# A change to a kernel

A Trainium2 kernel in Tile for eight cores. Each change is traced through the code before it is run; then its result is given, and at the end why.

## The inputs

From the reference program:

~~~python
D_MODEL = 1024
BATCH = 1
SEQ = 1024
DEPTH = 1
FOX_HEADS = 8
FOX_HEAD_DIM = 64
FOX_WIDTH = FOX_HEADS * FOX_HEAD_DIM
Q_BLOCK = 128
GLA_HEADS = 4
GLA_KEY_DIM = 64
GLA_VAL_DIM = 128
GLA_K_WIDTH = GLA_HEADS * GLA_KEY_DIM
GLA_V_WIDTH = GLA_HEADS * GLA_VAL_DIM
GLA_GATE_RANK = 16
GLA_TAU = 16.0
GLA_CHUNK = 64
POOL_WINDOWS = (2, 4, 8, 16)
POOL_GROUPS = len(POOL_WINDOWS)
POOL_GROUP_DIM = 128
POOL_WIDTH = POOL_GROUPS * POOL_GROUP_DIM
N_BRANCHES = 3
RMS_EPS = 1e-6
IN_SPLITS = (FOX_WIDTH, FOX_WIDTH, FOX_WIDTH, FOX_HEADS,
             GLA_K_WIDTH, GLA_K_WIDTH, GLA_V_WIDTH, GLA_GATE_RANK,
             POOL_WIDTH,
             FOX_WIDTH, GLA_V_WIDTH, POOL_WIDTH,
             N_BRANCHES * D_MODEL)
IN_WIDTH = sum(IN_SPLITS)
kernel_name = 'hybrid_fox_gla_pool_gated_block'
_drawn_inputs = setup_float32
def setup_float32(seed: int = 0) -> dict:
    key = jax.random.key(0)
    ks = jax.random.split(key, 18)
    f32 = jnp.float32
    def nrm(k, shape, std):
        return jax.random.normal(k, shape, f32) * std
    return {
        'x': nrm(ks[0], (BATCH, SEQ, D_MODEL), 1.0),
        'c': nrm(ks[1], (BATCH, D_MODEL), 1.0),
        'w_ada': nrm(ks[2], (DEPTH, D_MODEL, 3 * D_MODEL), 0.5 * D_MODEL ** -0.5),
        'b_ada': nrm(ks[3], (DEPTH, 3 * D_MODEL), 0.01),
        'g_pre': 1.0 + nrm(ks[4], (DEPTH, D_MODEL), 0.1),
        'g_post': 1.0 + nrm(ks[5], (DEPTH, D_MODEL), 0.1),
        'w_in': nrm(ks[6], (DEPTH, D_MODEL, IN_WIDTH), D_MODEL ** -0.5),
        'b_forget': 2.0 + nrm(ks[7], (DEPTH, FOX_HEADS), 0.5),
        'w_gla_gate': nrm(ks[8], (DEPTH, GLA_GATE_RANK, GLA_K_WIDTH), GLA_GATE_RANK ** -0.5),
        'b_gla_gate': nrm(ks[9], (DEPTH, GLA_K_WIDTH), 0.1),
        'g_gla_norm': 1.0 + nrm(ks[10], (DEPTH, GLA_V_WIDTH), 0.1),
        'w_pool': nrm(ks[11], (DEPTH, POOL_GROUPS, POOL_GROUP_DIM, POOL_GROUP_DIM), POOL_GROUP_DIM ** -0.5),
        'pool_scale': 1.0 + nrm(ks[12], (DEPTH, POOL_WIDTH), 0.1),
        'w_br_fox': nrm(ks[13], (DEPTH, FOX_WIDTH, D_MODEL), FOX_WIDTH ** -0.5),
        'w_br_gla': nrm(ks[14], (DEPTH, GLA_V_WIDTH, D_MODEL), GLA_V_WIDTH ** -0.5),
        'w_br_pool': nrm(ks[15], (DEPTH, POOL_WIDTH, D_MODEL), POOL_WIDTH ** -0.5),
        'w_out': nrm(ks[16], (DEPTH, D_MODEL, D_MODEL), D_MODEL ** -0.5),
    }
def setup_float32(seed=0):
    import zlib
    import numpy as np
    out = dict(_drawn_inputs(seed))
    spreads = {}
    factors = {'b_ada': 4.411, 'b_gla_gate': 5.77, 'g_gla_norm': 2.82, 'pool_scale': 3.156}
    for name, (base, spread) in spreads.items():
        noise = np.random.default_rng([zlib.crc32(name.encode()), seed]).standard_normal(out[name].shape)
        drawn = base * np.exp(spread * noise) if base else spread * noise
        out[name] = jnp.asarray(drawn.astype(out[name].dtype))
    for name, factor in factors.items():
        out[name] = (out[name] * factor).astype(out[name].dtype)
    return out
def setup_inputs():
    return {k: jnp.asarray(v).astype(jnp.bfloat16) for k, v in setup_float32(0).items()}
~~~

## The kernel

This version passes the check below.

~~~python
import numpy as np
import ml_dtypes
from contextlib import ExitStack
import concourse.bass as bass
from concourse import mybir
from concourse.libnrt import get_dma_mask_from_physical
from concourse.replica_groups import PhysicalAddress, logical_to_physical_core_id
BF = mybir.dt.bfloat16
F32 = mybir.dt.float32
ACTF = mybir.ActivationFunctionType
ALU = mybir.AluOpType
AX = mybir.AxisListType
GROUPS = [list(range(8))]
HEAD = ("core_a", "core_b")
ALLAX = ("core_a", "core_b", "hbm")
O_FQ, O_FK, O_FV, O_FF = 0, 512, 1024, 1536
O_GQ, O_GK, O_GV, O_LR = 1544, 1800, 2056, 2568
O_PU = 2584
O_ZF, O_ZG, O_ZP = 3096, 3608, 4120
O_M = 4632
def input_shard_spec():
    return {
        "x": (None, ALLAX, None),
        "w_ada": (None, None, ALLAX),
        "b_ada": (None, ALLAX),
        "b_forget": (None, ALLAX),
        "w_gla_gate": (None, None, HEAD),
        "b_gla_gate": (None, HEAD),
        "g_gla_norm": (None, HEAD),
        "w_pool": (None, HEAD, None, "hbm"),
        "pool_scale": (None, ALLAX),
    }
def _consts():
    idx = np.arange(128)
    ident = np.eye(128, dtype=np.float32)
    mask_s = np.where(idx[None, :] > idx[:, None], -1e30, 0.0)
    mask_t = mask_s.T
    tri = (idx[:, None] <= idx[None, :]).astype(np.float32)
    ones = np.ones((128, 128), np.float32)
    sel = np.zeros((128, 3, 128), np.float32)
    for k, r in enumerate((5, 6, 7)):
        sel[r, k, :] = 1.0
    cb = np.concatenate([ident, mask_s, mask_t, tri, ones, sel.reshape(128, 384)], axis=1)
    cf = np.concatenate([tri, ones, ident[:, :8]], axis=1)
    bands = np.zeros((4, 128, 2, 144), np.float32)
    for g, w in enumerate((2, 4, 8, 16)):
        tp = idx[:, None]
        t = np.arange(144)[None, :]
        win = ((t - w < tp) & (tp <= t)).astype(np.float32)
        eye = (tp == t).astype(np.float32)
        bands[g, :, 0] = win / np.minimum(t + 1, w) - eye
        bands[g, :, 1] = win / w - eye
    b16 = ml_dtypes.bfloat16
    return cb.astype(b16), cf.astype(np.float32), bands.reshape(4 * 128, 288).astype(b16)
def kernel(tc, ins, outs):
    nc = tc.nc
    out = outs[0]
    x, w_in = ins["x"], ins["w_in"]
    cb_np, cf_np, band_np = _consts()
    cb_d = nc.inline_tensor(cb_np, name="cb_const")
    cf_d = nc.inline_tensor(cf_np, name="cf_const")
    band_d = nc.inline_tensor(band_np, name="band_const")
    half_d = nc.inline_tensor(np.repeat(np.arange(2, dtype=np.float32), 64).reshape(128, 1), name="half_const")
    ET = mybir.EngineType
    V, A, G = nc.vector, nc.scalar, nc.gpsimd
    with (
        tc.sbuf_pool(name="const", bufs=1) as cp,
        tc.psum_pool(name="psm", bufs=8) as psm,
        ExitStack() as st,
    ):
        st.enter_context(tc.manual_schedule(engines={ET.Activation, ET.DVE, ET.PE, ET.SP, ET.Pool}))
        def small():
            return psm.tile([128, 512], F32, name="small")
        rows = cp.tile([8, 128], BF, name="rows")
        rows2 = cp.tile([11, 128], BF, name="rows2")
        cols = cp.tile([128, 8], BF, name="cols")
        cols2 = cp.tile([128, 11], BF, name="cols2")
        c_col, gpre, bada = cols[:], cols2[:, 0:8], cols2[:, 8:11]
        cb = cp.tile([128, 8 * 128], BF, name="cb")
        ident = cp.tile([128, 128], BF, name="ident")
        cf = cp.tile([128, 264], F32, name="cf")
        band = cp.tile([128, 2, 144], BF, name="band")
        bfor = cp.tile([128, 1], BF, name="bfor")
        bgla = cp.tile([128, 1], BF, name="bgla")
        ggla = cp.tile([128, 1], BF, name="ggla")
        pscale = cp.tile([64, 1], BF, name="pscale")
        wgate = cp.tile([16, 128], BF, name="wgate")
        wpool = cp.tile([128, 64], BF, name="wpool")
        halfc = cp.tile([64, 1], F32, name="halfc")
        ident = ident[:]
        mask_s = cb[:, 128:256]
        mask_t = cb[:, 256:384]
        tri = cb[:, 384:512]
        ones = cb[:, 512:640]
        wh = cp.tile([128, 8, 512], BF, name="wh")
        wn = cp.tile([128, 8, 273], BF, name="wn")
        hT = cp.tile([128, 8, 1024], BF, name="hT")
        hT_own = cp.tile([128, 8, 128], BF, name="hT_own")
        hT_half = cp.tile([128, 8, 512], BF, name="hT_half")
        nat = cp.tile([128, 8, 192], BF, name="nat")
        gvn = cp.tile([128, 4, 128], BF, name="gvn")
        lrn = cp.tile([128, 4, 16], BF, name="lrn")
        lrT = cp.tile([16, 512], BF, name="lrT")
        wbr = cp.tile([128, 3, 4, 1024], BF, name="wbr")
        oga = [cp.tile([128, 4, 128], BF, name=f"oga{b}") for b in range(3)]
        gall = cp.tile([128, 8, 128], BF, name="gall")
        og_src = cp.tile([128, 8, 128], BF, name="og_src")
        sall = cp.tile([64, 8, 128], F32, name="sall")
        macc = cp.tile([128, 8, 128], BF, name="macc")
        x_own = cp.tile([128, 1024], BF, name="x_own")
        wmp = st.enter_context(tc.sbuf_pool(name="wmp", bufs=3, reuse_waits="tile"))
        wp = st.enter_context(tc.sbuf_pool(name="work", bufs=1, reuse_waits="tile"))
        def f4(name):
            return wp.tile([128, 1024], F32, name=name, tag="f4", bufs=4)
        def tmp(name):
            return wp.tile([128, 1024], BF, name=name, tag="tmp", bufs=3)
        def big16(name):
            return wmp.tile([128, 8, 1024], BF, name=name, tag="big16")
        hr = big16("hr")[:].rearrange("p (a b) c -> p a (b c)", a=4).rearrange("p a (r f) -> p a r f", r=8)
        wpu = wp.tile([128, 8, 128], BF, name="wpu", tag="pn", bufs=4)
        wpuT = wp.tile([128, 8, 128], BF, name="wpuT", tag="pn", bufs=4)
        wada = wp.tile([128, 8, 384], BF, name="wada", tag="ada")
        gpost = wp.tile([128, 1024], BF, name="gpost")
        def wcols(dst, off, n):
            nc.sync.dma_start(
                out=dst,
                in_=w_in[0, :, bass.ds(off, n)].rearrange("(k p) c -> p k c", p=128),
                allow_slow_non_contiguous=True,
            )
        nc.sync.dma_start(out=x_own[:], in_=x[0])
        A.dma_start(out=ident, in_=cb_d[:, 0:128])
        G.dma_start(out=rows[0:8, :], in_=ins["c"][0, :].rearrange("(k p) -> k p", p=128))
        nc.sync.dma_start(out=wada[:], in_=ins["w_ada"][0].rearrange("(k p) c -> p k c", p=128))
        G.dma_start(out=rows2[0:8, :], in_=ins["g_pre"][0, :].rearrange("(k p) -> k p", p=128))
        G.dma_start(out=rows2[8:11, :], in_=ins["b_ada"][0, :].rearrange("(s p) -> s p", p=128))
        A.preload_act_table_set("natural_log_exp_and_others")
        eps = cp.tile([128, 1], F32, name="eps")
        wz = cp.tile([128, 512], BF, name="wz")
        modc = cp.tile([128, 8, 3], F32, name="modc")
        G.memset(eps[:], 1e-6)
        V.memset(wz[:], 0.0)
        cc1 = ExitStack()
        cc = cc1.enter_context(tc.collective(replica_groups=GROUPS, shared_outs=[modc[:]] + [hr[:, q] for q in range(4)], sems=5))
        pid = nc.partition_id()
        head = pid // 2
        half = pid % 2
        wcols(wh[:, :, 0:64], O_ZF + pid * 64, 64)
        wcols(wh[:, :, 64:128], O_ZP + pid * 64, 64)
        nc.sync.dma_start(out=wpool[:], in_=ins["w_pool"][0, 0])
        wcols(wpu[:], O_PU + head * 128, 128)
        e_c = cp.tile([128, 8], F32, name="e_c")
        r_c = cp.tile([128, 8], F32, name="r_c")
        sc = cp.tile([128, 8], BF, name="sc")
        mcol = cp.tile([128, 3], F32, name="mcol")
        acol = cp.tile([128, 8], F32, name="acol")
        ssq = cp.tile([128, 2], F32, name="ssq")
        ssq1 = cp.tile([128, 1], F32, name="ssq1")
        rstd = cp.tile([128, 1], F32, name="rstd")
        lnt = cp.tile([128, 1], F32, name="lnt")
        eps4 = cp.tile([128, 1], F32, name="eps4")
        modf = modc[:].rearrange("p r s -> p (r s)")
        def warm(n):
            for k in range(n):
                nc.tensor.matmul(small()[:], wz[:, 0:128], wz[:], start=True, stop=True)
        qa = wp.tile([128, 1024], BF, name="qa")
        ka = wp.tile([128, 1024], BF, name="ka")
        ff = cp.tile([128, 8], F32, name="ff")
        sgn = cp.tile([128, 1], F32, name="sgn")
        zer = cp.tile([128, 8], F32, name="zer")
        lfx = cp.tile([128, 8], F32, name="lfx")
        gsc = cp.tile([128, 1], F32, name="gsc")
        bglaf = cp.tile([128, 1], F32, name="bglaf")
        nbgla = cp.tile([128, 1], F32, name="nbgla")
        bforf = cp.tile([128, 1], F32, name="bforf")
        pscf = cp.tile([64, 1], F32, name="pscf")
        G.memset(sgn[0:64, :], -1.0 / 16)
        G.memset(sgn[64:128, :], 1.0 / 16)
        G.memset(zer[:], 0.0)
        G.memset(lfx[:], 0.0)
        G.memset(eps4[:], 4e-6)
        warm(7)
        junk = f4("junk")
        xn = wp.tile([128, 1024], BF, name="xn", tag="pn", bufs=4)
        xT = [cp.tile([128, 512], BF, name=f"xT{q}") for q in range(2)]
        A.activation(junk[:, 0:512], x_own[:, 0:512], ACTF.Square, accum_out=ssq[:, 0:1])
        V.scalar_tensor_tensor(junk[:, 512:1024], x_own[:, 512:1024], 1.0, x_own[:, 512:1024], ALU.mult, ALU.mult, accum_out=ssq[:, 1:2])
        V.tensor_tensor(ssq1[:], ssq[:, 0:1], ssq[:, 1:2], ALU.add)
        A.activation(lnt[:], ssq1[:], ACTF.Ln, scale=1.0 / 1024, bias=eps[:])
        A.activation(rstd[:], lnt[:], ACTF.Exp, scale=-0.5)
        p_c = psm.tile([128, 8], BF, name="small")
        nc.tensor.transpose(p_c[:], rows[:], ident[0:8, 0:8])
        V.tensor_copy(cols[:], p_c[:])
        A.activation(e_c[:], c_col, ACTF.Exp, scale=-1.0)
        V.tensor_scalar(xn[:], x_own[:], rstd[:], None, ALU.mult)
        p_t = [psm.tile([128, 4, 128], F32, name="small") for q in range(2)]
        for k in range(8):
            nc.tensor.matmul(p_t[k // 4][:, k % 4, :], xn[:, k * 128:(k + 1) * 128], ident, start=True, stop=True)
        V.tensor_copy(xT[0][:], p_t[0][:].rearrange("p k t -> p (k t)"))
        A.copy(xT[1][:], p_t[1][:].rearrange("p k t -> p (k t)"))
        V.tensor_scalar(e_c[:], e_c[:], 1.0, None, ALU.add)
        V.reciprocal(r_c[:], e_c[:])
        V.tensor_tensor(sc[:], r_c[:], c_col, ALU.mult)
        p_c2 = psm.tile([128, 11], BF, name="small")
        nc.tensor.transpose(p_c2[:], rows2[:], ident[0:11, 0:11])
        V.tensor_copy(cols2[:], p_c2[:])
        warm(1)
        psm_mod = small()
        for s in range(3):
            for k in range(8):
                nc.tensor.matmul(psm_mod[:, s:s + 1], wada[:, k, s * 128:(s + 1) * 128], sc[:, k:k + 1], start=(k == 0), stop=(k == 7))
        warm(3)
        V.tensor_tensor(mcol[:], psm_mod[:, 0:3], bada, ALU.add)
        inc = {}
        for q in (0, None, 1, 2, 3):
            if q is None:
                inc[4] = cc.remote_dma_broadcast_einops(modc[:], mcol[:], remote_sem=cc.sems[4], repeat="R p f -> S p R f")
            else:
                inc[q] = cc.remote_dma_broadcast_einops(hr[:, q], xT[q // 2][:, (q % 2) * 256:(q % 2 + 1) * 256], remote_sem=cc.sems[q], repeat="R p f -> S p R f")
        cc.wait_inc(cc.sems[4], inc[4], acquire=[modc[:]])
        for q in range(4):
            cc.wait_inc(cc.sems[q], inc[q], acquire=[hr[:, q]])
        cc1.close()
        cc2 = ExitStack()
        cc = cc2.enter_context(tc.collective(replica_groups=GROUPS, shared_outs=[sall[:], oga[0][:], oga[1][:], gall[:]], sems=4))
        p_w = [psm.tile([128, 4, 128], F32, name="small") for q in range(2)]
        for k in range(8):
            nc.tensor.matmul(p_w[k // 4][:, k % 4, :], wpu[:, k, :], ident, start=True, stop=True)
        V.tensor_copy(wpuT[:, 0:4, :], p_w[0][:])
        A.copy(wpuT[:, 4:8, :], p_w[1][:])
        warm(2)
        p_wp = small()
        for k in range(8):
            nc.tensor.matmul(p_wp[:, k * 64:(k + 1) * 64], wpuT[:, k, :], wpool[:], start=True, stop=True)
        A.copy(wn[:, :, 0:64], p_wp[:].rearrange("p (k c) -> p k c", k=8))
        wcols(wn[:, :, 64:128], O_FV + pid * 64, 64)
        wcols(wn[:, :, 128:129], O_FF + pid, 1)
        wcols(wh[:, :, 128:192], O_FQ + pid * 64, 64)
        wcols(wh[:, :, 192:256], O_FK + pid * 64, 64)
        nc.sync.dma_start(out=bfor[:], in_=ins["b_forget"][:, :].to_broadcast([128, 1]))
        wcols(wn[:, :, 257:273], O_LR, 16)
        wcols(wn[:, :, 129:257], O_GV + head * 128, 128)
        nc.sync.dma_start(out=wgate[:, 0:64], in_=ins["w_gla_gate"][0])
        nc.sync.dma_start(out=wgate[:, 64:128], in_=ins["w_gla_gate"][0])
        nc.sync.dma_start(out=bgla[0:64, :], in_=ins["b_gla_gate"][0, :].unsqueeze(1))
        nc.sync.dma_start(out=bgla[64:128, :], in_=ins["b_gla_gate"][0, :].unsqueeze(1))
        nc.sync.dma_start(out=cf[:], in_=cf_d[:])
        nc.sync.dma_start(out=cb[:], in_=cb_d[:])
        wcols(wh[:, :, 256:320], O_GQ + head * 64, 64)
        wcols(wh[:, :, 320:384], O_GK + head * 64, 64)
        wcols(wh[:, :, 384:512], O_ZG + head * 128, 128)
        landed = []
        scr = cp.tile([1, 32], BF, name="scr")
        def big_load(dst, src, probe):
            n = len(landed)
            if n >= 3:
                nc.sync.dma_start(out=scr[0:1, n:n + 1], in_=landed[n - 3])
            nc.sync.dma_start(out=dst, in_=src)
            landed.append(probe)
        wms = {}
        def load_wm(b):
            wms[b] = big16("wm")
            c0 = O_M + (2, 0, 1)[b] * 1024
            for k in range(0, 8, 2):
                big_load(wms[b][:, k:k + 2, :], w_in[0, k * 128:(k + 2) * 128, c0:c0 + 1024].rearrange("(k p) c -> p k c", p=128), wms[b][0:1, k, 0:1])
        load_wm(0)
        nc.sync.dma_start(out=band[:], in_=band_d[bass.ds(head * 128, 128), :].rearrange("p (a b) -> p a b", a=2))
        nc.sync.dma_start(out=pscale[:], in_=ins["pool_scale"][0, :].unsqueeze(1))
        nc.sync.dma_start(out=ggla[:], in_=ins["g_gla_norm"][0, :].unsqueeze(1))
        nc.sync.dma_start(out=halfc[:], in_=half_d[bass.ds(half * 64, 64), :])
        load_wm(1)
        load_wm(2)
        big_load(gpost[:], ins["g_post"][:, :].to_broadcast([128, 1024]), gpost[0:1, 0:1])
        for b in range(3):
            w = ins[("w_br_pool", "w_br_fox", "w_br_gla")[b]][0].rearrange("(j p) d -> p j d" if b == 2 else "(p j) d -> p j d", j=4)
            for j in range(0, 4, 2):
                big_load(wbr[:, b, j:j + 2], w[:, j:j + 2], wbr[0:1, b, j, 0:1])
        V.scalar_tensor_tensor(acol[:], modf[:, 8:16], 1.0, gpre, ALU.add, ALU.mult)
        for k in range(8):
            src = hr[:, k // 2, :, (k % 2) * 128:(k % 2 + 1) * 128]
            dst = hT[:, k, :].rearrange("p (r t) -> p r t", r=8)
            if k in (3,):
                A.activation(dst, src, ACTF.Identity, scale=acol[:, k:k + 1], bias=modf[:, k:k + 1])
            else:
                V.tensor_scalar(dst, src, acol[:, k:k + 1], modf[:, k:k + 1], ALU.mult, ALU.add)
        gcol = cp.tile([128, 8], BF, name="gcol")
        G.tensor_copy(gcol[:], modf[:, 16:24])
        for k in range(8):
            G.tensor_copy(hT_half[:, k, :], hT[:, k, bass.ds(half * 512, 512)])
        V.tensor_copy(hT_own[:], hT[:, :, bass.ds(pid * 128, 128)])
        G.tensor_copy(bforf[:], bfor[:])
        G.memset(qa[64:96, :], 0.0)
        G.memset(qa[64:66, :], 1.0)
        G.memset(ka[64:96, :], 0.0)
        G.memset(nat[:, :, 128:192], 1.0)
        G.memset(og_src[:], 0.0)
        G.tensor_copy(bglaf[:], bgla[:])
        G.tensor_scalar(nbgla[:], bgla[:], -1.0, None, ALU.mult)
        G.tensor_copy(pscf[:], pscale[:])
        G.tensor_copy(gsc[:], ggla[:])
        def proj(c0, c1, h, src=None):
            ps = small()
            for k in range(8):
                mv = hT[:, k, h * 512:(h + 1) * 512] if src is None else src[:, k, :]
                nc.tensor.matmul(ps[0:c1 - c0, :], wh[:, k, c0:c1], mv, start=(k == 0), stop=(k == 7))
            return ps
        p_z = [small(), small()]
        for k in range(8):
            for h in range(2):
                nc.tensor.matmul(p_z[h][:], wh[:, k, 0:128], hT[:, k, h * 512:(h + 1) * 512], start=(k == 0), stop=(k == 7))
        szp = wp.tile([64, 1024], BF, name="szp")[:]
        szf = wp.tile([64, 1024], BF, name="szf")[:]
        A.preload_act_table_set("silu_and_others")
        for h in range(2):
            A.activation(szp[:, h * 512:(h + 1) * 512], p_z[h][64:128, :], ACTF.Silu)
            A.activation(szf[:, h * 512:(h + 1) * 512], p_z[h][0:64, :], ACTF.Silu)
        A.preload_act_table_set("natural_log_exp_and_others")
        gg = wp.tile([128, 1024], F32, name="gg")
        for h in range(2):
            hs = slice(h * 512, (h + 1) * 512)
            pg = small()
            for k in range(4):
                nc.tensor.matmul(pg[:, k * 128:(k + 1) * 128], gcol[:, 4 * h + k:4 * h + k + 1].to_broadcast([128, 128]), ident, start=True, stop=True)
            V.tensor_copy(gg[:, hs], pg[:])
        def nat_pair(t):
            ps = small()
            for i in range(2):
                for k in range(8):
                    nc.tensor.matmul(ps[:, i * 129:(i + 1) * 129], hT[:, k, (t + i) * 128:(t + i + 1) * 128], wn[:, k, 0:129], start=(k == 0), stop=(k == 7))
            psv = ps[:, 0:258].rearrange("p (i c) -> p i c", i=2)
            V.tensor_copy(ff[:, t:t + 2], psv[:, :, 128])
            A.copy(nat[:, t:t + 2, 0:128], psv[:, :, 0:128])
        def gv_pair(t):
            ps = small()
            for i in range(2):
                for k in range(8):
                    nc.tensor.matmul(ps[:, i * 144:(i + 1) * 144], hT_half[:, k, (t + i) * 128:(t + i + 1) * 128], wn[:, k, 129:273], start=(k == 0), stop=(k == 7))
            psv = ps[:, 0:288].rearrange("p (i c) -> p i c", i=2)
            V.tensor_copy(lrn[:, t:t + 2, :], psv[:, :, 128:144])
            A.copy(gvn[:, t:t + 2, :], psv[:, :, 0:128])
        fill_ps = {}
        tg = wp.tile([128, 3, 8, 128], BF, name="tg", tag="ada")
        def fill_mm(b, q, es=range(4)):
            if 0 in es:
                fill_ps[b, q] = small()
            ps = fill_ps[b, q]
            for e in es:
                col = (q * 4 + e) * 128
                for k in range(8):
                    nc.tensor.matmul(ps[:, e * 128:(e + 1) * 128], wms[b][:, k, col:col + 128], hT_own[:, k, :], start=(k == 0), stop=(k == 7))
        def fill_out(b, q, eng=None):
            dst, src = tg[:, b, q * 4:(q + 1) * 4, :], fill_ps[b, q][:].rearrange("p (a b) -> p a b", a=4)
            if eng is A:
                A.copy(dst, src)
            else:
                V.tensor_copy(dst, src)
        fqk_ps = {}
        def fqk_mm(h, ks):
            if 0 in ks:
                fqk_ps[h] = small()
            for k in ks:
                nc.tensor.matmul(fqk_ps[h][:], wh[:, k, 128:256], hT[:, k, h * 512:(h + 1) * 512], start=(k == 0), stop=(k == 7))
        def fqk(h, ks=range(8)):
            hs = slice(h * 512, (h + 1) * 512)
            fqk_mm(h, ks)
            p_fqk = fqk_ps[h]
            if h == 0:
                V.tensor_scalar(qa[0:64, hs], p_fqk[0:64, :], 0.125, None, ALU.mult)
                V.tensor_copy(ka[0:64, hs], p_fqk[64:128, :])
            else:
                A.mul(qa[0:64, hs], p_fqk[0:64, :], 0.125)
                A.copy(ka[0:64, hs], p_fqk[64:128, :])
        for t in range(0, 8, 2):
            nat_pair(t)
        fa = cp.tile([128, 8], F32, name="fa")
        fm = cp.tile([128, 8], F32, name="fm")
        lf = cp.tile([128, 8], F32, name="lf")
        A.activation(fa[:], ff[:], ACTF.Abs, bias=bforf[:])
        A.activation(fa[:], fa[:], ACTF.Exp, scale=-1.0)
        A.activation(fa[:], fa[:], ACTF.Ln, bias=1.0)
        V.tensor_scalar(fm[:], ff[:], bforf[:], 0.0, ALU.add, ALU.min)
        V.tensor_tensor(lf[:], fm[:], fa[:], ALU.subtract)
        V.tensor_tensor_scan(lfx[:, 1:8], lf[:, 0:7], zer[:, 0:7], 0.0, ALU.add, ALU.add)
        gv_pair(0)
        gv_pair(2)
        p_f = small()
        nc.tensor.matmul(p_f[:, 0:8], cf[:, 0:128], lf[:], start=True, stop=False)
        nc.tensor.matmul(p_f[:, 0:8], cf[:, 128:256], lfx[:], start=False, stop=True)
        fqk_mm(0, range(0, 2))
        hl = cp.tile([128, 8, 2], BF, name="hl")
        V.tensor_scalar(hl[:, :, 0], p_f[:, 0:8], -1.0, None, ALU.mult)
        V.scalar_tensor_tensor(hl[:, :, 1], p_f[:, 0:8], -1.0, hl[:, :, 0], ALU.mult, ALU.subtract)
        p_lr = psm.tile([16, 4, 128], BF, name="small")
        for c in range(4):
            nc.tensor.transpose(p_lr[:, c, :], lrn[:, c, :], ident)
        fqk_mm(0, range(2, 4))
        V.tensor_copy(lrT[:], p_lr[:].rearrange("p c t -> p (c t)"))
        nm = cp.tile([128, 8], F32, name="nm")
        nm2 = cp.tile([128, 4, 2], F32, name="nm2")
        s_ps = {}
        pn = {}
        ptp = {}
        pT = [wp.tile([128, i + 1, 128], BF, name=f"pT{i}") for i in range(8)]
        def s_pass(i):
            w = (i + 1) * 128
            s_ps[i] = []
            for hh, h in enumerate(range(0, w, 512)):
                ps = small()
                e = min(w, h + 512)
                diag = e == w
                nc.tensor.matmul(ps[:, 0:e - h], qa[0:66, i * 128:(i + 1) * 128], ka[0:66, h:e], start=True, stop=not diag, skip_group_check=True)
                if diag:
                    nc.tensor.matmul(ps[:, w - 128 - h:w - h], ident, mask_s, start=False, stop=True, skip_group_check=True)
                s_ps[i].append((ps, h, e))
        def s_max(i):
            for hh, (ps, h, e) in enumerate(s_ps[i]):
                dst = nm[:, i:i + 1] if i < 4 else nm2[:, i - 4, hh:hh + 1]
                V.tensor_reduce(dst, ps[:, 0:e - h], AX.X, ALU.max, negate=True)
            if i >= 4:
                V.tensor_tensor(nm[:, i:i + 1], nm2[:, i - 4, 0:1], nm2[:, i - 4, 1:2], ALU.min)
        def s_exp(i):
            pn[i] = wp.tile([128, 1024], BF, name="pn", tag="pn", bufs=4)
            for ps, h, e in s_ps[i]:
                A.activation(pn[i][:, h:e], ps[:, 0:e - h], ACTF.Exp, bias=nm[:, i:i + 1])
        def p_trans(i):
            ptp[i] = psm.tile([128, 8, 128], BF, name="small")
            for j in range(i + 1):
                nc.tensor.transpose(ptp[i][:, j, :], pn[i][:, j * 128:(j + 1) * 128], ident)
        def p_evac(i, eng=None):
            if eng is A:
                A.copy(pT[i][:], ptp[i][:, 0:i + 1, :])
            else:
                V.tensor_copy(pT[i][:], ptp[i][:, 0:i + 1, :])
        for h in range(2):
            p_hl = small()
            for i in range(4):
                nc.tensor.matmul(p_hl[0:2, i * 128:(i + 1) * 128], hl[:, 4 * h + i, :], ident, start=True, stop=True)
            A.copy(ka[64:66, h * 512:(h + 1) * 512], p_hl[0:2, :])
        p_gl = small()
        nc.tensor.matmul(p_gl[:], wgate[:], lrT[:], start=True, stop=True)
        ga = f4("ga")[:, 0:512]
        gm = f4("gm")[:, 0:512]
        A.activation(ga, p_gl[:], ACTF.Abs, bias=bglaf[:])
        A.activation(gm, p_gl[:], ACTF.Relu, scale=-1.0, bias=nbgla[:])
        A.activation(ga, ga, ACTF.Exp, scale=-1.0)
        A.activation(ga, ga, ACTF.Ln, bias=1.0)
        fqk(0, range(4, 8))
        p_qk = proj(256, 384, 0, hT_half)
        cum = f4("cum")[:, 0:512].rearrange("p (a b) -> p a b", a=4)
        V.tensor_tensor_scan(cum.rearrange("p a b -> p (a b)"), gm, ga, 0.0, ALU.add, ALU.add)
        rel = f4("rel")[:, 0:512].rearrange("p (a b) -> p a b", a=4)
        relf = rel.rearrange("p a b -> p (a b)")
        V.tensor_tensor(rel, cum, cum[:, :, 63:64].to_broadcast([128, 4, 128]), ALU.subtract)
        V.tensor_scalar(relf, relf, -1280.0, 1280.0, ALU.max, ALU.min)
        dif = cp.tile([64, 4, 4], F32, name="dif")
        dec = cp.tile([64, 4, 4], F32, name="dec")
        last = cum[0:64, :, 127]
        mid = cum[0:64, :, 63]
        G.tensor_copy(dif[:, 0, 0:1], cum[0:64, 0, 127:128])
        G.tensor_tensor(dif[:, 0, 1:4], cum[0:64, 1:4, 127], cum[0:64, 0:3, 127], ALU.subtract)
        G.tensor_tensor(dif[:, 1, :], last, mid, ALU.subtract)
        G.tensor_copy(dif[:, 2, 0:1], cum[0:64, 0, 63:64])
        G.tensor_tensor(dif[:, 2, 1:4], cum[0:64, 1:4, 63], cum[0:64, 0:3, 127], ALU.subtract)
        G.tensor_copy(dif[:, 3, :], mid)
        for i in range(4):
            s_pass(i)
            s_max(i)
        A.activation(relf, relf, ACTF.Exp, scale=sgn[:])
        for i in range(2):
            s_exp(i)
        A.activation(dec[:], dif[:], ACTF.Exp, scale=-1.0 / 16)
        qq = wp.tile([64, 512], BF, name="qq")
        kk = wp.tile([64, 512], BF, name="kk")
        V.tensor_tensor(kk[:], p_qk[64:128, :], relf[64:128, :], ALU.mult)
        fqk(1)
        V.scalar_tensor_tensor(qq[:], p_qk[0:64, :], 0.125, relf[0:64, :], ALU.mult, ALU.mult)
        for i in range(2, 4):
            s_exp(i)
        p_zg = proj(384, 512, 0, hT_half)
        zgr = wp.tile([128, 512], BF, name="zgr")
        A.copy(zgr[:], p_zg[:])
        p_kt = psm.tile([128, 4, 64], BF, name="small")
        for c in range(4):
            nc.tensor.transpose(p_kt[:, c, :], kk[:, c * 128:(c + 1) * 128], cb[0:64, 0:64])
        kkn = wp.tile([128, 4, 64], BF, name="kkn")
        V.tensor_copy(kkn[:], p_kt[:])
        for i in range(2):
            p_trans(i)
            p_evac(i)
        s_pass(4)
        s_max(4)
        s_exp(4)
        for i in range(2, 4):
            p_trans(i)
            p_evac(i)
        s_pass(5)
        s_max(5)
        s_exp(5)
        p_u = small()
        for c in range(4):
            nc.tensor.matmul(p_u[0:64, c * 128:(c + 1) * 128], kkn[:, c, :], gvn[:, c, :], start=True, stop=True)
        fill_mm(0, 0, (0, 1))
        p_trans(4)
        s_pass(6)
        ub = f4("ub")[0:64, 0:512].rearrange("p (a b) -> p a b", a=4)
        V.tensor_tensor(ub, p_u[0:64, :].rearrange("p (a b) -> p a b", a=4), dec[:, 1, :].unsqueeze(2).to_broadcast([64, 4, 128]), ALU.mult)
        s_max(6)
        p_evac(4)
        op_s = tmp("op_s")[0:64, :]
        for h in range(2):
            p_d = small()
            for i in range(4 * h, 4 * h + 4):
                o = (i % 4) * 128
                nc.tensor.matmul(p_d[0:64, o:o + 128], nat[:, i, 0:64], band[:, min(i, 1), 0:128], start=(o == 0), stop=True, skip_group_check=True)
                if i:
                    nc.tensor.matmul(p_d[0:64, o:o + 16], nat[:, i - 1, 0:64], band[:, min(i - 1, 1), 128:144], start=False, stop=True, skip_group_check=True)
            A.activation(op_s[:, h * 512:(h + 1) * 512], p_d[0:64, :], ACTF.Identity, scale=pscf[:])
        s_exp(6)
        fill_mm(0, 0, (2, 3))
        fill_out(0, 0, A)
        p_trans(5)
        s_pass(7)
        s_max(7)
        s_exp(7)
        for c in range(1, 4):
            V.scalar_tensor_tensor(ub[:, c, :], ub[:, c - 1, :], dec[:, 0, c:c + 1], ub[:, c, :], ALU.mult, ALU.add)
        inc_s = cc.remote_dma_broadcast_einops(sall[:], ub[:, 3, :], remote_sem=cc.sems[3], repeat="R p f -> S p R f")
        p_evac(5)
        p_sc = small()
        for c in range(4):
            nc.tensor.matmul(p_sc[:, c * 128:(c + 1) * 128], kk[:, c * 128:(c + 1) * 128], qq[:, c * 128:(c + 1) * 128], start=True, stop=True)
        p_trans(6)
        p_evac(6)
        rl = f4("rl")
        rl0 = f4("rl0")[0:64, :]
        ft1 = tmp("ft1")[0:64, :]
        def pv(h):
            hs = slice(h * 512, (h + 1) * 512)
            p_pv = small()
            for i in range(4 * h, 4 * h + 4):
                o = (i % 4) * 128
                for j in range(i + 1):
                    nc.tensor.matmul(p_pv[:, o:o + 128], nat[:, j, 64:192], pT[i][:, j, :], start=(j == 0), stop=(j == i))
            A.activation(rl[64:128, hs], p_pv[64:128, :], ACTF.Ln)
            A.activation(rl0[:, hs], rl[64:128, hs], ACTF.Exp, scale=-1.0)
            return p_pv
        def pv_out(h, p_pv):
            hs = slice(h * 512, (h + 1) * 512)
            V.tensor_tensor(ft1[:, hs], p_pv[0:64, :], rl0[:, hs], ALU.mult)
        p_pv0 = pv(0)
        p_trans(7)
        p_evac(7)
        scm = tmp("scm")[:, 0:512].rearrange("p (a b) -> p a b", a=4)
        V.tensor_tensor(scm, p_sc[:].rearrange("p (a b) -> p a b", a=4), tri.unsqueeze(1).to_broadcast([128, 4, 128]), ALU.mult)
        sb = wp.tile([64, 3, 128], BF, name="sb")
        V.tensor_tensor(sb[:], ub[:, 0:3, :], dec[:, 2, 1:4].unsqueeze(2).to_broadcast([64, 3, 128]), ALU.mult)
        V.tensor_tensor(szp, op_s, szp, ALU.mult)
        pat = dict(rearrange="R (p j) (S t) -> S (R p) j t", sizes={"j": 4, "t": 128})
        inc_p = cc.remote_dma_broadcast_einops(oga[0][:], szp, remote_sem=cc.sems[0], **pat)
        cc.wait_inc(cc.sems[3], inc_s, acquire=[sall[:]])
        G.tensor_tensor(gg[:], gg[:], gpost[:], ALU.mult)
        sin = cp.tile([64, 1, 128], F32, name="sin")
        sin3 = wp.tile([64, 4, 128], BF, name="sin3")
        V.tensor_scalar(sin[:], sall[:, bass.ds(head * 2, 1), :], halfc[:], None, ALU.mult)
        V.tensor_tensor(sin3[:], sin[:].to_broadcast([64, 4, 128]), dec[:, 3, :].unsqueeze(2).to_broadcast([64, 4, 128]), ALU.mult)
        pv_out(0, p_pv0)
        fill_mm(0, 1)
        wout = big16("wout")
        for h in range(2):
            for k in range(0, 8, 4):
                big_load(wout[:, k:k + 4, h * 512:(h + 1) * 512], ins["w_out"][0, k * 128:(k + 4) * 128, h * 512:(h + 1) * 512].rearrange("(k p) d -> p k d", p=128), wout[0:1, k, h * 512:h * 512 + 1])
        fill_out(0, 1)
        pv_out(1, pv(1))
        V.tensor_tensor(szf, ft1, szf, ALU.mult)
        inc_f = cc.remote_dma_broadcast_einops(oga[1][:], szf, remote_sem=cc.sems[1], **pat)
        p_og = small()
        for c in range(4):
            nc.tensor.matmul(p_og[:, c * 128:(c + 1) * 128], gvn[:, c, :], scm[:, c, :], start=(c == 0), stop=False, skip_group_check=True)
        for c in range(1, 4):
            nc.tensor.matmul(p_og[:, c * 128:(c + 1) * 128], sb[:, c - 1, :], qq[:, c * 128:(c + 1) * 128], start=False, stop=False, skip_group_check=True)
        for c in range(4):
            nc.tensor.matmul(p_og[:, c * 128:(c + 1) * 128], sin3[:, c, :], qq[:, c * 128:(c + 1) * 128], start=False, stop=True, skip_group_check=True)
        osq = tmp("osq")[:, 0:512]
        grs = f4("grs")[:, 0:512]
        gt1 = tmp("gt1")[:, 0:512]
        A.activation(osq, p_og[:], ACTF.Square)
        fill_mm(1, 0)
        fill_out(1, 0)
        p_ss = small()
        nc.tensor.matmul(p_ss[:], ones, osq, start=True, stop=True)
        A.activation(grs, p_ss[:], ACTF.Ln, scale=1.0 / 128, bias=eps[:])
        A.activation(grs, grs, ACTF.Exp, scale=-0.5)
        V.scalar_tensor_tensor(gt1, p_og[:], gsc[:], grs, ALU.mult, ALU.mult)
        fill_mm(1, 1)
        fill_out(1, 1)
        A.preload_act_table_set("silu_and_others")
        A.activation(zgr[:], zgr[:], ACTF.Silu)
        V.tensor_tensor(og_src[:, bass.ds(half * 4, 4), :], gt1.rearrange("p (c t) -> p c t", c=4), zgr[:].rearrange("p (c t) -> p c t", c=4), ALU.mult)
        inc_g = cc.remote_dma_broadcast_einops(gall[:], og_src[:].rearrange("p s t -> p (s t)"), remote_sem=cc.sems[2], rearrange="R p (S t) -> S p R t", sizes={"t": 128})
        cc.wait_inc(cc.sems[0], inc_p, acquire=[oga[0][:]])
        cc.wait_inc(cc.sems[1], inc_f, acquire=[oga[1][:]])
        cc.wait_inc(cc.sems[2], inc_g, acquire=[gall[:]])
        cc2.close()
        G.tensor_copy(oga[2][:].unsqueeze(1), gall[:].rearrange("p (h u) t -> p u h t", u=2)[:, bass.ds(pid // 4, 1), :, :])
        A.activation(tg[:, 0], tg[:, 0], ACTF.Tanh, scale=0.5)
        A.activation(tg[:, 1], tg[:, 1], ACTF.Tanh, scale=0.5)
        fill_mm(2, 0)
        fill_out(2, 0)
        fill_mm(2, 1)
        fill_out(2, 1)
        A.activation(tg[:, 2], tg[:, 2], ACTF.Tanh, scale=0.5)
        A.preload_act_table_set("natural_log_exp_and_others")
        ytmp = tmp("ytmp")[:].rearrange("p (a b) -> p a b", a=8)
        for q in range(2):
            for b in range(3):
                ps = small()
                for e in range(4):
                    dt = q * 4 + e
                    for j in range(4):
                        nc.tensor.matmul(ps[:, e * 128:(e + 1) * 128], wbr[:, b, j, dt * 128:(dt + 1) * 128], oga[b][:, j, :], start=(j == 0), stop=(j == 3))
                sl = slice(q * 4, q * 4 + 4)
                dst = macc if b == 0 else ytmp
                V.scalar_tensor_tensor(dst[:, sl, :], tg[:, b, sl, :], 1.0, ps[:].rearrange("p (a b) -> p a b", a=4), ALU.add, ALU.mult)
                if b:
                    V.tensor_tensor(macc[:, sl, :], ytmp[:, sl, :], macc[:, sl, :], ALU.add)
        mT = macc
        oss = cp.tile([128, 3], F32, name="oss")
        os1 = cp.tile([128, 1], F32, name="os1")
        ors = cp.tile([128, 1], F32, name="ors")
        junk2 = wp.tile([128, 512], BF, name="junk2")
        ft = f4("ft")
        p_out = [small() for q in range(3)]
        cuts = [(0, 512), (512, 896), (896, 1024)]
        for q, ks in ((0, range(4)), (1, range(4)), (0, range(4, 8)), (1, range(4, 8)), (2, range(8))):
            a, e = cuts[q]
            for k in ks:
                nc.tensor.matmul(p_out[q][:, 0:e - a], mT[:, k, :], wout[:, k, a:e], start=(k == 0), stop=(k == 7))
        for q, (a, e) in enumerate(cuts):
            A.activation(junk2[:, 0:e - a], p_out[q][:, 0:e - a], ACTF.Square, scale=1.0 / 32, accum_out=oss[:, q:q + 1])
            if q < 2:
                V.tensor_tensor(ft[:, a:e], p_out[q][:, 0:e - a], gg[:, a:e], ALU.mult)
        V.tensor_scalar(os1[:], oss[:, 0:1], oss[:, 1:2], eps4[:], ALU.add, ALU.add)
        A.activation(ors[:], oss[:, 2:3], ACTF.Ln, bias=os1[:])
        A.activation(ors[:], ors[:], ACTF.Exp, scale=-0.5)
        V.tensor_tensor(ft[:, 896:1024], p_out[2][:, 0:128], gg[:, 896:1024], ALU.mult)
        fin = wp.tile([128, 1024], BF, name="fin")
        for q in range(4):
            qs = slice(q * 256, (q + 1) * 256)
            V.scalar_tensor_tensor(fin[:, qs], ft[:, qs], ors[:], x_own[:, qs], ALU.mult, ALU.add)
        every = big16("every")
        pieces = [(0, 64, 0, 256), (64, 128, 0, 256), (0, 128, 256, 512), (0, 128, 512, 768), (0, 128, 768, 1024)]
        with tc.collective(replica_groups=GROUPS, shared_outs=[every[:]], sems=len(pieces)) as cc:
            recv = cc.sems
            for arm in tc.SwitchCoreId([ET.Pool, ET.SP], n=128):
                rank = arm.logical % 8
                base = arm.logical - rank
                home = [PhysicalAddress.from_phys(logical_to_physical_core_id(base + r, arm.node_id_4), node_id=arm.node_id_4) for r in range(8)]
                masks = [get_dma_mask_from_physical(home[r].phys, home[0].phys) for r in range(8)]
                total = sum(bin(m).count("1") for m in masks[1:])
                if rank == 0:
                    cc.wait_entry_barrier(synchronizes=[every[:]])
                    nc.sync.dma_start(out=out[0, 0:128, 0:512], in_=fin[:, 0:512])
                    nc.sync.dma_start(out=out[0, 0:128, 512:1024], in_=fin[:, 512:1024])
                for q, (p0, p1, c0, c1) in enumerate(pieces):
                    if rank:
                        cc.remote_dma(every[p0:p1, rank, c0:c1], fin[p0:p1, c0:c1], remote_sem=recv[q], pid=home[0].pnc, routing_id=home[0].rid, dma_engine_mask=masks[rank])
                    else:
                        cc.wait_inc(recv[q], total, acquire=[every[p0:p1, 1:8, c0:c1]])
                        nc.sync.dma_start(out=out[0, 128:1024, c0:c1].rearrange("(r p) d -> p r d", p=128)[p0:p1], in_=every[p0:p1, 1:8, c0:c1])
~~~

## The check

Each version is built for the chip and then run in the instruction-level simulator with its race detector on. The run must end, and the outputs must be finite and agree with the reference within bounds. A version can fail by a data race, a semaphore race, a deadlock, NaN or inf, wrong values, a read of memory that it has not written, or a refusal by the build. The simulator fills memory that was never written with NaN and refuses most reads of bytes that still belong to an earlier tile. Tile gives a tile its slot at its first write; tiles of one tag take their slots in the order in which the code first writes them, while other ready work may be reordered; a deadlock over slots is found when the kernel is built. The race detector takes semaphore waits and drains, with what follows from them, as order. Queue order serves between TensorE's matmuls and transposes, except in the row-tile case below; on another engine it does not order a compute instruction's write after an earlier compute instruction's read, whatever the distance. It also counts as data races, when nothing orders them, two engines on one PSUM bank and 32-partition quadrant, reads included; two matmuls from different row tiles of one tiling mode into one bank and quadrant; and two Pool instructions in which different Q7 cores both read or both write the same 16 partitions, the cores being counted from each operand's start partition. A wait on an engine's compute instruction covers its earlier compute instructions. Most reads of SBUF or PSUM bytes last written under another tensor's name are refused, padding included.

## Change 1, to the kernel above

~~~diff
--- before.py
+++ after.py
@@ -37,11 +37,7 @@
     mask_t = mask_s.T
     tri = (idx[:, None] <= idx[None, :]).astype(np.float32)
     ones = np.ones((128, 128), np.float32)
-    sel = np.zeros((128, 3, 128), np.float32)
-    for k, r in enumerate((5, 6, 7)):
-        sel[r, k, :] = 1.0
-    cb = np.concatenate([ident, mask_s, mask_t, tri, ones, sel.reshape(128, 384)], axis=1)
-    cf = np.concatenate([tri, ones, ident[:, :8]], axis=1)
+    cb = np.concatenate([ident, mask_s, mask_t, tri, ones], axis=1)
     bands = np.zeros((4, 128, 2, 144), np.float32)
     for g, w in enumerate((2, 4, 8, 16)):
         tp = idx[:, None]
@@ -51,14 +47,13 @@
         bands[g, :, 0] = win / np.minimum(t + 1, w) - eye
         bands[g, :, 1] = win / w - eye
     b16 = ml_dtypes.bfloat16
-    return cb.astype(b16), cf.astype(np.float32), bands.reshape(4 * 128, 288).astype(b16)
+    return cb.astype(b16), bands.reshape(4 * 128, 288).astype(b16)
 def kernel(tc, ins, outs):
     nc = tc.nc
     out = outs[0]
     x, w_in = ins["x"], ins["w_in"]
-    cb_np, cf_np, band_np = _consts()
+    cb_np, band_np = _consts()
     cb_d = nc.inline_tensor(cb_np, name="cb_const")
-    cf_d = nc.inline_tensor(cf_np, name="cf_const")
     band_d = nc.inline_tensor(band_np, name="band_const")
     half_d = nc.inline_tensor(np.repeat(np.arange(2, dtype=np.float32), 64).reshape(128, 1), name="half_const")
     ET = mybir.EngineType
@@ -76,9 +71,8 @@
         cols = cp.tile([128, 8], BF, name="cols")
         cols2 = cp.tile([128, 11], BF, name="cols2")
         c_col, gpre, bada = cols[:], cols2[:, 0:8], cols2[:, 8:11]
-        cb = cp.tile([128, 8 * 128], BF, name="cb")
+        cb = cp.tile([128, 5 * 128], BF, name="cb")
         ident = cp.tile([128, 128], BF, name="ident")
-        cf = cp.tile([128, 264], F32, name="cf")
         band = cp.tile([128, 2, 144], BF, name="band")
         bfor = cp.tile([128, 1], BF, name="bfor")
         bgla = cp.tile([128, 1], BF, name="bgla")
@@ -167,7 +161,9 @@
         ff = cp.tile([128, 8], F32, name="ff")
         sgn = cp.tile([128, 1], F32, name="sgn")
         zer = cp.tile([128, 8], F32, name="zer")
-        lfx = cp.tile([128, 8], F32, name="lfx")
+        lfw = cp.tile([128, 2, 8], F32, name="lfw")
+        lfb = cp.tile([128, 3, 2, 8], BF, name="lfb")
+        lf, lfx = lfw[:, 0, :], lfw[:, 1, :]
         gsc = cp.tile([128, 1], F32, name="gsc")
         bglaf = cp.tile([128, 1], F32, name="bglaf")
         nbgla = cp.tile([128, 1], F32, name="nbgla")
@@ -176,7 +172,7 @@
         G.memset(sgn[0:64, :], -1.0 / 16)
         G.memset(sgn[64:128, :], 1.0 / 16)
         G.memset(zer[:], 0.0)
-        G.memset(lfx[:], 0.0)
+        G.memset(lfw[:], 0.0)
         G.memset(eps4[:], 4e-6)
         warm(7)
         junk = f4("junk")
@@ -203,7 +199,7 @@
         p_c2 = psm.tile([128, 11], BF, name="small")
         nc.tensor.transpose(p_c2[:], rows2[:], ident[0:11, 0:11])
         V.tensor_copy(cols2[:], p_c2[:])
-        warm(1)
+        warm(2)
         psm_mod = small()
         for s in range(3):
             for k in range(8):
@@ -243,7 +239,6 @@
         nc.sync.dma_start(out=wgate[:, 64:128], in_=ins["w_gla_gate"][0])
         nc.sync.dma_start(out=bgla[0:64, :], in_=ins["b_gla_gate"][0, :].unsqueeze(1))
         nc.sync.dma_start(out=bgla[64:128, :], in_=ins["b_gla_gate"][0, :].unsqueeze(1))
-        nc.sync.dma_start(out=cf[:], in_=cf_d[:])
         nc.sync.dma_start(out=cb[:], in_=cb_d[:])
         wcols(wh[:, :, 256:320], O_GQ + head * 64, 64)
         wcols(wh[:, :, 320:384], O_GK + head * 64, 64)
@@ -373,18 +368,23 @@
             nat_pair(t)
         fa = cp.tile([128, 8], F32, name="fa")
         fm = cp.tile([128, 8], F32, name="fm")
-        lf = cp.tile([128, 8], F32, name="lf")
         A.activation(fa[:], ff[:], ACTF.Abs, bias=bforf[:])
         A.activation(fa[:], fa[:], ACTF.Exp, scale=-1.0)
         A.activation(fa[:], fa[:], ACTF.Ln, bias=1.0)
         V.tensor_scalar(fm[:], ff[:], bforf[:], 0.0, ALU.add, ALU.min)
-        V.tensor_tensor(lf[:], fm[:], fa[:], ALU.subtract)
-        V.tensor_tensor_scan(lfx[:, 1:8], lf[:, 0:7], zer[:, 0:7], 0.0, ALU.add, ALU.add)
+        V.tensor_tensor(lf, fm[:], fa[:], ALU.subtract)
+        V.tensor_tensor_scan(lfw[:, 1, 1:8], lfw[:, 0, 0:7], zer[:, 0:7], 0.0, ALU.add, ALU.add)
+        V.tensor_copy(lfb[:, 0], lfw[:])
+        V.tensor_tensor(lfw[:], lfw[:], lfb[:, 0], ALU.subtract)
+        V.tensor_copy(lfb[:, 1], lfw[:])
+        V.tensor_tensor(lfb[:, 2], lfw[:], lfb[:, 1], ALU.subtract)
         gv_pair(0)
         gv_pair(2)
         p_f = small()
-        nc.tensor.matmul(p_f[:, 0:8], cf[:, 0:128], lf[:], start=True, stop=False)
-        nc.tensor.matmul(p_f[:, 0:8], cf[:, 128:256], lfx[:], start=False, stop=True)
+        for k in range(3):
+            nc.tensor.matmul(p_f[:, 0:8], tri, lfb[:, k, 0, :], start=(k == 0), stop=False)
+        for k in range(3):
+            nc.tensor.matmul(p_f[:, 0:8], ones, lfb[:, k, 1, :], start=False, stop=(k == 2))
         fqk_mm(0, range(0, 2))
         hl = cp.tile([128, 8, 2], BF, name="hl")
         V.tensor_scalar(hl[:, :, 0], p_f[:, 0:8], -1.0, None, ALU.mult)
@@ -547,6 +547,7 @@
             hs = slice(h * 512, (h + 1) * 512)
             V.tensor_tensor(ft1[:, hs], p_pv[0:64, :], rl0[:, hs], ALU.mult)
         p_pv0 = pv(0)
+        fill_mm(0, 1, (0,))
         p_trans(7)
         p_evac(7)
         scm = tmp("scm")[:, 0:512].rearrange("p (a b) -> p a b", a=4)
@@ -563,7 +564,7 @@
         V.tensor_scalar(sin[:], sall[:, bass.ds(head * 2, 1), :], halfc[:], None, ALU.mult)
         V.tensor_tensor(sin3[:], sin[:].to_broadcast([64, 4, 128]), dec[:, 3, :].unsqueeze(2).to_broadcast([64, 4, 128]), ALU.mult)
         pv_out(0, p_pv0)
-        fill_mm(0, 1)
+        fill_mm(0, 1, (1, 2, 3))
         wout = big16("wout")
         for h in range(2):
             for k in range(0, 8, 4):
@@ -636,11 +637,11 @@
                 nc.tensor.matmul(p_out[q][:, 0:e - a], mT[:, k, :], wout[:, k, a:e], start=(k == 0), stop=(k == 7))
         for q, (a, e) in enumerate(cuts):
             A.activation(junk2[:, 0:e - a], p_out[q][:, 0:e - a], ACTF.Square, scale=1.0 / 32, accum_out=oss[:, q:q + 1])
-            if q < 2:
-                V.tensor_tensor(ft[:, a:e], p_out[q][:, 0:e - a], gg[:, a:e], ALU.mult)
-        V.tensor_scalar(os1[:], oss[:, 0:1], oss[:, 1:2], eps4[:], ALU.add, ALU.add)
         A.activation(ors[:], oss[:, 2:3], ACTF.Ln, bias=os1[:])
         A.activation(ors[:], ors[:], ACTF.Exp, scale=-0.5)
+        V.tensor_tensor(ft[:, 0:512], p_out[0][:, 0:512], gg[:, 0:512], ALU.mult)
+        V.tensor_scalar(os1[:], oss[:, 0:1], oss[:, 1:2], eps4[:], ALU.add, ALU.add)
+        V.tensor_tensor(ft[:, 512:896], p_out[1][:, 0:384], gg[:, 512:896], ALU.mult)
         V.tensor_tensor(ft[:, 896:1024], p_out[2][:, 0:128], gg[:, 896:1024], ALU.mult)
         fin = wp.tile([128, 1024], BF, name="fin")
         for q in range(4):
~~~

### Trace

1. The diff, hunk by hunk.
- `_consts`: `sel` and the float32 table `cf` go. `cb` becomes five 128-column blocks, and the function returns two arrays.
- `kernel` head: `cf_d` goes, and two names are unpacked.
- Const tiles: `cb` shrinks to [128, 640] BF, and tile `cf` goes.
- New tiles `lfw` [128,2,8] F32 and `lfb` [128,3,2,8] BF; `lf` and `lfx` become views of `lfw`.
- `G.memset(lfw[:], 0.0)` replaces the memset of `lfx`.
- `warm(1)` becomes `warm(2)` before `psm_mod`, which is one more `small` tile.
- The DMA into `cf` goes.
- The forget gate: the old tile `lf` goes. Four Vector instructions split `lfw` into three bf16 parts, and six matmuls replace two into `p_f[:, 0:8]`.
- `fill_mm(0, 1)` is split into `(0,)` after `pv(0)` and `(1, 2, 3)` later.
- The tail: the two `ft` products and the write of `os1` leave the loop region and now stand after the two `ors` activations.

2. Constants. The order is ident 0:128, mask_s 128:256, mask_t 256:384, tri 384:512, ones 512:640. The slices `tri = cb[:, 384:512]` and `ones = cb[:, 512:640]` end at column 640, the new tile width. `cb_d` is 128 x 640, so `dma_start(out=cb[:], in_=cb_d[:])` matches in shape. `cb[0:64, 0:64]` is still ident. Does any printed line still name `cf`, `sel` or `cf_d`? The only readers were the two old matmuls and the DMA, all removed. The DMA writes `cb` before the matmuls in the code, so Tile orders them.

3. `lfw`. `G.memset(lfw[:], 0.0)` writes all 16 columns first. `V.tensor_tensor(lf, fm[:], fa[:], ALU.subtract)` then writes columns 0:8 of row 0. The scan writes `lfw[:, 1, 1:8]`, seven elements, from `lfw[:, 0, 0:7]` and `zer[:, 0:7]`. Element `lfw[:, 1, 0]` keeps the memset zero, the correct exclusive sum for block 0. Pool and Vector accesses are ordered by Tile, since it records the overlap.

4. The split. `lfb[:, 0]` is the bf16 rounding of `lfw`. The residual is then formed in place with equal shapes [128,2,8], rounded into `lfb[:, 1]`, and the last residual goes into `lfb[:, 2]`. In-place subtraction has identical input and output patterns, so no partial overlap arises. Each part carries about 8 significant bits, so three carry about 24. The three parts add up to nearly the float32 value. All slots of `lfb` are written before the matmuls read them, and all operands start at partition 0.

5. The matmuls. Stationary `tri` and `ones` are bf16 [128,128], the moving operand is `lfb[:, k, 0, :]` or `lfb[:, k, 1, :]` with 8 columns. The flags are k=0 `start=True`, then five with `start=False`, and the last has `stop=True`. Does another group open in the same bank in between? `p_f` is its own `small` tile of one bank, and `fqk_mm(0, range(0, 2))` follows on another tile. By the Trainium skill's PSUM page the first matmul clears the bits over its bank and the rest add. The sum equals the old float32 products within rounding, because tri and ones are exact in bf16.

6. PSUM slots. `warm(2)` adds one tile with no reader, freed after its matmul. For the fill, the first-write order is ptp4, s6 (2), p_d (2), ptp5, s7 (2), p_sc, ptp6, p_pv0, fill(0,1), ptp7. Eight tiles before fill(0,1) is the first `p_d`, read by an earlier Identity activation. Eight before ptp7 is the second `p_d`, read likewise. Does the longer life of the fill tile block anything? `fill_out(0, 1)` precedes `pv(1)`, and no producer before it needs that slot. Live then are p_sc, p_pv0, fill and ptp7, four of eight.

7. Fill halves. `if 0 in es` allocates on the `(0,)` call, and `(1, 2, 3)` reuses `fill_ps[0, 1]`. Each e is its own k loop with start at k=0, on columns e*128, and a finished column block is never accumulated onto later, so clearing bits in the bank costs nothing. `wms[0]` and `hT_own` were written long before.

8. Tail. The loop now holds only three Square activations writing `oss[:, 0:1]`, `oss[:, 1:2]`, `oss[:, 2:3]`. The next line is `A.activation(ors[:], oss[:, 2:3], ACTF.Ln, bias=os1[:])`. Who writes `os1` before it? The tile is `os1 = cp.tile([128, 1], F32, name="os1")` in the const pool, a fresh name. Its sole writer, `V.tensor_scalar(os1[:], oss[:, 0:1], oss[:, 1:2], eps4[:], ALU.add, ALU.add)`, now comes after both `ors` activations and the first `ft` product.

9. Could the scheduler place the Vector write first, since it waits only on `oss`? Tile derives its dependencies from the order in which instructions are traced. The read comes first in that order, so the write becomes a write after a read and must wait for the Ln. Nothing gives the Ln a producer for `os1`. No loop supplies a value from an earlier trip, as this region is straight-line code. Does an earlier line touch those bytes under another name? Each const tile has its own name, and a read of bytes under another name would be refused as well.

10. The remaining tail. `ft[:, 0:512]` uses `p_out[0][:, 0:512]`; `ft[:, 512:896]` uses `p_out[1][:, 0:384]`, matching `cuts`; `ft[:, 896:1024]` is as before. All of `ft` is written before `fin`. These products are sound; only the `os1` line is out of place.

11. Weighing. The constants, split, accumulation and fill halves all close. The one fault is certain on every schedule: the Ln takes its bias from a tile with no earlier write. It meets unwritten memory before any output value is formed, so NaN or wrong results would only be consequences. The forecast is a read of never-written memory at the `ors` Ln.

Verdict before the run: it reads memory that it has not written, or goes out of bounds (chance of passing: 3 in 100).

### Result

The version read memory that it had not written, or went out of bounds.

~~~text
concourse.bass_interp.WorkerFailure: Worker process crashed during simulation: 2 (exit code 1), 3 (exit code 1), 5 (exit code 1), 6 (exit code 1), 7 (exit code 1), 8 (exit code 1)
Worker 2 raised RuntimeError: Attempt to read data for sbuf tensor os1_1263 (id: 127) accessed memory that's uninitialized
(The other workers' errors are in this exception's `raised`, and on stderr.)
~~~

## Trying a fix

Steps 8 and 9 found this fault: the message's uninitialized sbuf tensor os1_1263 is the tile os1, which the Ln on ors takes as bias=os1[:] before its sole writer. The writer needs only oss and eps4, so it can stand directly before that Ln, leaving the moved ft products alone.

~~~diff
--- before.py
+++ after.py
@@ -638,8 +638,8 @@
         for q, (a, e) in enumerate(cuts):
             A.activation(junk2[:, 0:e - a], p_out[q][:, 0:e - a], ACTF.Square, scale=1.0 / 32, accum_out=oss[:, q:q + 1])
+        V.tensor_scalar(os1[:], oss[:, 0:1], oss[:, 1:2], eps4[:], ALU.add, ALU.add)
         A.activation(ors[:], oss[:, 2:3], ACTF.Ln, bias=os1[:])
         A.activation(ors[:], ors[:], ACTF.Exp, scale=-0.5)
         V.tensor_tensor(ft[:, 0:512], p_out[0][:, 0:512], gg[:, 0:512], ALU.mult)
-        V.tensor_scalar(os1[:], oss[:, 0:1], oss[:, 1:2], eps4[:], ALU.add, ALU.add)
         V.tensor_tensor(ft[:, 512:896], p_out[1][:, 0:384], gg[:, 512:896], ALU.mult)
         V.tensor_tensor(ft[:, 896:1024], p_out[2][:, 0:128], gg[:, 896:1024], ALU.mult)
~~~

With the writer of os1 in front, the Ln waits for a written bias, and the Vector line waits for the first two Square sums. No tile or PSUM slot is added. What remains is a fault that the early stop hid after the tail, or a value or slot error in the split of lfw or the fill halves; shapes, flags and the live tiles count out soundly, and the run had already come as far as os1. Chance of passing: 93 in 100.

The patched version passed the check.

The run confirms that the moved write of `os1` was the one fault the check finds; on a chip the patched version was not run. The patch cures it and adds no wait beyond the one the bias needs. It gives up the place of the `ft[:, 0:512]` product ahead of the `os1` line: on Vector that product now stands behind a line that waits for the second Square. The other hunks passed together, and no run tested one alone.

## Why change 1 failed

The rule is that Tile takes dependencies from the order in which the code issues accesses, so a read gets as its producer only a write that stands earlier in the code. It comes from the trace's reading of Tile, and the check refuses most reads of memory never written, this bias included.

Before the change the Vector line stood between the Squares and the Ln, and that place alone protected the bias. On a chip (not run) the Ln would take whatever SBUF held as its bias, since the Trainium skill's ScalarE page gives `func(scale * in + bias)`. The harm is real, beyond the checker.

The trace in hindsight. The forecast was right, and by the real cause. Step 8 decided it, by asking who writes `os1` before the Ln; step 9 closed the one escape, that a scheduler might issue the Vector write first.

Step 6 counts rightly: eight tiles before the fill is the first `p_d`, and eight before ptp7 is the second.

The patched version keeps the bf16 split, the shorter constants and the split fill, so its pass bears out steps 2 to 7 as far as the simulator goes.

To carry over. When instructions around a tail are reordered, find for each moved or overtaken read the write of that tile that stands earlier in the code; a tile with one writer placed after its reader is read unwritten.
